# A change to a kernel

A Trainium2 kernel in Tile. Each change is traced through the code before it is run; then its result is given, and at the end why.

## The inputs

From the reference program:

~~~python
D_MODEL = 1024
BATCH = 1
SEQ = 256
DEPTH = 1
N_MIXERS = 4
RMS_EPS = 1e-6
N_MOD = 6
SB_HEADS = 16
SB_HEAD_DIM = D_MODEL // SB_HEADS
SB_QBLOCK = 128
GLA_HEADS = 4
GLA_DK = D_MODEL // (2 * GLA_HEADS)
GLA_DV = D_MODEL // GLA_HEADS
GLA_GATE_RANK = 16
GLA_GATE_TAU = 16.0
GLA_CHUNK = 64
GLA_IN = 2 * GLA_HEADS * GLA_DK + 2 * GLA_HEADS * GLA_DV + GLA_GATE_RANK
CONV_WIDTH = 3
DIL_PATTERNS = ((128, 1), (512, 4), (2048, 16))
DIL_GROUPS = len(DIL_PATTERNS)
DIL_HEADS = 8
DIL_HEAD_DIM = 64
DIL_QBLOCK = 128
MOE_GROUPS = 4
MOE_PER_GROUP = 8
MOE_EXPERTS = MOE_GROUPS * MOE_PER_GROUP
MOE_TOPK = 2
MOE_D_FF = D_MODEL // 2
MOE_BLOCK = 128
N_SB = (DEPTH + 3) // N_MIXERS
N_GLA = (DEPTH + 2) // N_MIXERS
N_CONV = (DEPTH + 1) // N_MIXERS
N_DIL = DEPTH // N_MIXERS
CHUNK = 64
M_HEADS = 4
M_HEAD_DIM = D_MODEL // M_HEADS
M_WIDTH = M_HEADS * M_HEAD_DIM
CONV_K = 4
SGU_BLOCK = 128
SGU_GROUPS = 4
SGU_WIDTH = D_MODEL
SGU_GROUP_DIM = SGU_WIDTH // SGU_GROUPS
def setup_inputs(seed=0):
    out = dict(first_inputs(seed))
    for name, value in second_inputs(seed + 1).items():
        if name != "x":
            out[name + "_2"] = value
    return out
def setup_inputs(seed=0):
    import zlib
    import numpy as np
    out = dict(_drawn_inputs(seed))
    spreads = {}
    factors = {'ada_b': 3.695,
     'norm_g': 4.145,
     'moe_b_grp': 8.0,
     'moe_b_exp': 8.0,
     'mlstm_conv_b_2': 8.0,
     'mlstm_b_igate_2': 200.0,
     'mlstm_head_norm_g_2': 4.508,
     'sgu_norm_g_2': 4.004,
     'sgu_norm_b_2': 30.099,
     'ffn2_norm_g_2': 3.111}
    for name, (base, spread) in spreads.items():
        noise = np.random.default_rng([zlib.crc32(name.encode()), seed]).standard_normal(out[name].shape)
        drawn = base * np.exp(spread * noise) if base else spread * noise
        out[name] = __import__('jax').numpy.asarray(drawn.astype(out[name].dtype))
    for name, factor in factors.items():
        out[name] = (out[name] * factor).astype(out[name].dtype)
    return out
~~~

## The kernel

This version passes the check below.

~~~python
from contextlib import ExitStack
import numpy as np
import concourse.bass as bass
import concourse.tile as tile
from concourse import mybir
from concourse._compat import with_exitstack
F32 = mybir.dt.float32
F32R = mybir.dt.float32r
BF16 = mybir.dt.bfloat16
I32 = mybir.dt.int32
AF = mybir.ActivationFunctionType
ALU = mybir.AluOpType
AX = mybir.AxisListType
PSUM = bass.MemoryType.PSUM
P = 128
D = 1024
T = 256
KT = D // P
NF = 2816 // P
NEG = -1.0e30
RMS_EPS = 1e-6
LN_EPS = 1e-5
RING = 13
PK_C, PK_G1, PK_AB, PK_G2, PK_F1, PK_MX, PK_F2 = 0, 8, 16, 32, 40, 48, 56
PK_CW, PK_CB, PK_BS, PK_RB, PK_BI = 64, 128, 144, 148, 149
PK_RW, PK_WS = 150, 150 + 288
PK_N = PK_WS + 512
KC_ID, KC_NT, KC_IO, KC_W8, KC_W4, KC_RT, KC_AM, KC_DM = 0, 128, 256, 288, 296, 300, 428, 812
KC_N = 1196
@with_exitstack
def tile_model(ctx: ExitStack, tc: tile.TileContext, a, out, dbg=None):
    nc = tc.nc
    cp = ctx.enter_context(tc.tile_pool(name="const", bufs=1))
    ring = ctx.enter_context(tc.tile_pool(name="ring", bufs=RING))
    ring2 = ctx.enter_context(tc.tile_pool(name="ring2", bufs=1))
    wsp = ctx.enter_context(tc.tile_pool(name="wsplit", bufs=3))
    hsp = ctx.enter_context(tc.tile_pool(name="hsplit", bufs=1))
    t4p = ctx.enter_context(tc.tile_pool(name="t4", bufs=5))
    t1p = ctx.enter_context(tc.tile_pool(name="t1", bufs=6))
    smp = ctx.enter_context(tc.tile_pool(name="small", bufs=4))
    pz = ctx.enter_context(tc.tile_pool(name="psz", bufs=2, space=PSUM))
    pg = ctx.enter_context(tc.tile_pool(name="psg", bufs=4, space=PSUM))
    V, S, G, PE = nc.vector, nc.scalar, nc.gpsimd, nc.tensor
    def dump(name, ap):
        if dbg is not None and name in dbg:
            nc.gpsimd.dma_start(dbg[name], ap)
    def w8(name, shape=(P, 2048), dt=F32):
        return ring.tile(list(shape), dt, tag="w", name=name)
    def t4(name, shape=(P, 1024), dt=F32):
        return t4p.tile(list(shape), dt, tag="t4", name=name)
    def t1(name, shape=(P, 256), dt=F32):
        return t1p.tile(list(shape), dt, tag="t1", name=name)
    def sm(name, shape, dt=F32):
        return smp.tile(list(shape), dt, tag=f"s{int(np.prod(shape[1:]))}", name=name)
    def zt(name):
        return pz.tile([P, 2, 512], F32, tag="z", name=name)
    def gt(name, shape=(P, 512)):
        return pg.tile(list(shape), F32, tag="g", name=name)
    def load(ap, name):
        t = w8(name, (P,) + tuple(ap.shape[1:]))
        nc.sync.dma_start(t, ap)
        return t
    def mm(o, l, r, start, stop, **kw):
        PE.matmul(o, l, r, start=start, stop=stop, **kw)
    x = cp.tile([P, 2, D], F32, name="x")
    pk = cp.tile([P, PK_N], F32, name="pk")
    kc = cp.tile([P, KC_RT], F32, name="kc")
    nc.sync.dma_start(pk[:, 0:PK_CW], a["pk"][:, 0:PK_CW])
    nc.sync.dma_start(kc, a["kc"][:, 0:KC_RT])
    nc.sync.dma_start(x, a["x"].rearrange("(t p) d -> p t d", p=P))
    G.dma_start(pk[:, PK_CW:PK_N], a["pk"][:, PK_CW:PK_N])
    ident = kc[:, KC_ID:KC_ID + P]
    ntri = kc[:, KC_NT:KC_NT + P]
    kcm = t4("kcm", (P, KC_N - KC_RT))
    G.dma_start(kcm, a["kc"][:, KC_RT:KC_N])
    kb = cp.tile([P, KC_N - KC_RT], BF16, name="kb")
    V.tensor_copy(kb, kcm)
    rtri = kb[:, 0:P]
    amask = kb[:, KC_AM - KC_RT:KC_AM - KC_RT + 384]
    dmask = kb[:, KC_DM - KC_RT:KC_DM - KC_RT + 384]
    identb = cp.tile([P, P], BF16, name="identb")
    V.tensor_copy(identb, ident)
    onesb = cp.tile([P, P], BF16, name="onesb")
    V.memset(onesb, 1.0)
    cond = cp.tile([P, KT], F32, name="cond")
    cond32 = cp.tile([P, KT, 32], F32, name="cond32")
    nones = cp.tile([P, P], F32, name="nones")
    V.memset(nones, -1.0)
    def rsqrt(v, n, name):
        i = sm(name + "_i", (P, n), I32)
        V.tensor_scalar(i, v.bitcast(I32), -0.5, 1597463007.0, ALU.mult, ALU.add)
        vh = sm(name + "_h", (P, n))
        V.tensor_scalar(vh, v, -0.5, None, ALU.mult)
        cur = i.bitcast(F32)
        q = sm(name + "_q", (P, n))
        y = sm(name + "_y", (P, n))
        for _ in range(3):
            V.tensor_tensor(q, cur, cur, ALU.mult)
            V.tensor_tensor(q, q, vh, ALU.mult)
            V.scalar_tensor_tensor(y, q, 1.5, cur, ALU.add, ALU.mult)
            cur = y
        return y
    def sumsq(src, dst, name):
        j = t4(name + "_j")
        S.activation(j, src, AF.Square, accum_out=dst)
    def rms_scale(src, name):
        ss = sm(name + "_ss", (P, 2))
        for tb in range(2):
            sumsq(src[:, tb, :], ss[:, tb:tb + 1], name)
        v = sm(name + "_v", (P, 2))
        V.tensor_scalar(v, ss, 1.0 / D, RMS_EPS, ALU.mult, ALU.add)
        return rsqrt(v, 2, name)
    def split_w(src, name):
        n = src.shape[1:]
        wr = wsp.tile([P] + list(n), F32R, tag="wr", name=name + "r")
        wl = wsp.tile([P] + list(n), F32R, tag="wl", name=name + "l")
        S.activation(wr, src, AF.Copy)
        V.tensor_tensor(wl, src, wr.bitcast(F32), ALU.subtract)
        return wr, wl
    def transposed(src, kt, name):
        t = gt(name, (P, T))
        for tb in range(2):
            PE.transpose(t[:, tb * P:(tb + 1) * P], src[:, tb, kt * P:(kt + 1) * P], ident)
        return t
    def split_h(dstr, dstl, t, kt, scale, bias, name):
        h = t1(name)
        if bias is None:
            S.activation(dstr[:, kt, :], t, AF.Identity, scale=scale)
            V.tensor_scalar(h, t, scale, None, ALU.mult)
        else:
            S.activation(dstr[:, kt, :], t, AF.Identity, scale=scale, bias=bias)
            V.tensor_scalar(h, t, scale, bias, ALU.mult, ALU.add)
        V.tensor_tensor(dstl[:, kt, :], h, dstr[:, kt, :].bitcast(F32), ALU.subtract)
    def h_tiles(name):
        return (hsp.tile([P, KT, T], F32R, tag="hr", name=name + "r"),
                hsp.tile([P, KT, T], F32R, tag="hl", name=name + "l"))
    def mm_feat(o, wr, wl, hr, hl):
        for k in range(KT):
            mm(o, wr[:, k, :], hr[:, k, :], k == 0, False)
            mm(o, wr[:, k, :], hl[:, k, :], False, False)
            mm(o, wl[:, k, :], hr[:, k, :], False, k == KT - 1)
    def mm_tok(o, xr, xl, wr, wl, start, stop):
        mm(o, xr, wr, start, False)
        mm(o, xr, wl, False, False)
        mm(o, xl, wr, False, stop)
    r1 = rms_scale(x, "rms1")
    xh = w8("xh1", (P, 2, D))
    for tb in range(2):
        V.tensor_scalar(xh[:, tb], x[:, tb], r1[:, tb:tb + 1], None, ALU.mult)
    xT = w8("xT", (P, KT, T))
    for k2 in range(4):
        t = gt(f"xT{k2}", (P, 2, T))
        for kk in range(2):
            for tb in range(2):
                k = 2 * k2 + kk
                PE.transpose(t[:, kk, tb * P:(tb + 1) * P], xh[:, tb, k * P:(k + 1) * P], ident)
        S.activation(xT[:, 2 * k2:2 * k2 + 2, :], t, AF.Copy)
    ins = S.activation(cond, pk[:, PK_C:PK_C + KT], AF.Silu)
    with tc.issue_after(ins.ins):
        set_exp = S.preload_act_table_set("natural_log_exp_and_others")
    V.tensor_copy(cond32, cond[:, :, None].to_broadcast([P, KT, 32]))
    mod1 = cp.tile([P, 2, KT], F32, name="mod1")
    sh1, sc1 = mod1[:, 0], mod1[:, 1]
    A1 = cp.tile([P, KT], F32, name="A1")
    h1r, h1l = h_tiles("h1")
    ada_b1 = pk[:, PK_AB:PK_AB + 16].rearrange("p (j c) -> p j c", j=2)
    def mod1_half(hf):
        ps = gt(f"mod1_ps{hf}")
        for k2 in range(4):
            w = load(a["ada1"][hf, k2], f"ada1_{hf}{k2}")
            for kk in range(2):
                for j in range(2):
                    g = 32 * (2 * kk + j)
                    c = 1024 * kk + 512 * j
                    mm(ps[g:g + 32, :], cond32[:, 2 * k2 + kk, :], w[:, c:c + 512], k2 == 0, k2 == 3)
        r = t4(f"mod1_{hf}", (P, 512))
        V.tensor_copy(r, ps)
        t = gt(f"mod1t{hf}", (P, 4, P))
        for c in range(4):
            PE.transpose(t[:, c, :], r[:, c * P:(c + 1) * P], ident)
        t = t.rearrange("p c (j r) -> p j c r", r=32)[:, :, :, 0]
        ks = slice(4 * hf, 4 * hf + 4)
        V.tensor_tensor(mod1[:, :, ks], t[:, 0:2], ada_b1[:, :, ks], ALU.add)
        V.tensor_tensor(mod1[:, :, ks], t[:, 2:4], mod1[:, :, ks], ALU.add)
        V.scalar_tensor_tensor(A1[:, ks], sc1[:, ks], 1.0, pk[:, PK_G1 + 4 * hf:PK_G1 + 4 * hf + 4], ALU.add, ALU.mult)
        for kt in range(4 * hf, 4 * hf + 4):
            split_h(h1r, h1l, xT[:, kt, :], kt, A1[:, kt:kt + 1], sh1[:, kt:kt + 1], f"h1_{kt}")
    v = w8("v", (P, 2, D))
    pv = [zt(f"v{tb}") for tb in range(2)]
    def values(kh):
        for hf in range(2):
            w = wv[kh][hf]
            for k2 in range(2):
                wr, wl = split_w(w[:, 2 * k2:2 * k2 + 2, :], f"wv{hf}{kh}{k2}")
                for kk in range(2):
                    k = 4 * kh + 2 * k2 + kk
                    for tb in range(2):
                        c = slice(tb * P, (tb + 1) * P)
                        mm_tok(pv[tb][:, hf, :], h1r[:, k, c], h1l[:, k, c], wr[:, kk, :], wl[:, kk, :],
                               k == 0, k == KT - 1)
    mod1_half(0)
    wv = [[load(a["sbv"][hf, 0], f"wv{hf}0") for hf in range(2)]]
    mod1_half(1)
    wv.append([load(a["sbv"][hf, 1], f"wv{hf}1") for hf in range(2)])
    values(0)
    values(1)
    for tb in range(2):
        S.activation(v[:, tb], pv[tb].rearrange("p h n -> p (h n)"), AF.Copy)
    dump("h1r", h1r.bitcast(F32))
    adab = t4("adab12", (P, 2, 512))
    for s in range(2):
        src = a["ada_b"]
        ap = bass.AP(tensor=src.tensor, offset=src.offset + 2048 * (s + 1), ap=[[512, 4], [0, 32], [1, 512]])
        G.dma_start(adab[:, s, :], ap)
    modT = cp.tile([P, 2, 4, 4], F32, name="modT")
    def mod_mm(ps, w, k):
        for j in range(4):
            mm(ps[32 * j:32 * j + 32, :], cond32[:, k, :], w[:, 512 * j:512 * j + 512], k == 0, k == KT - 1)
    def mod_end(s, ps):
        r = t4(f"mod{s}", (P, 512))
        V.tensor_tensor(r, ps, adab[:, s], ALU.add)
        t = gt(f"modt{s}", (P, 4, P))
        for c in range(4):
            PE.transpose(t[:, c, :], r[:, c * P:(c + 1) * P], ident)
        V.tensor_copy(modT[:, s], t.rearrange("p c (j r) -> p j c r", r=32)[:, :, :, 0])
        return r
    oTr = w8("oTr", (P, KT, T), F32R)
    oTl = w8("oTl", (P, KT, T), F32R)
    def attend(p, qT, kT):
        z = zt(f"z{p}")
        sp = t4(f"sp{p}", (P, 2, 384))
        hs = [(h, slice(64 * h, 64 * h + 64)) for h in range(2)]
        for h, r in hs:
            mm(z[:, h, 0:384], identb, amask, True, False)
        for h, r in hs:
            mm(z[:, h, 0:256], kT[r, 0:128], qT[r, 0:256], False, False)
        for h, r in hs:
            mm(z[:, h, 256:384], kT[r, 128:256], qT[r, 128:256], False, True)
        with tc.issue_after(set_exp.ins):
            S.activation(sp, z[:, :, 0:384], AF.Abs)
        S.activation(sp, sp, AF.Exp, scale=-1.0)
        S.activation(sp, sp, AF.Ln, bias=1.0)
        V.scalar_tensor_tensor(sp, z[:, :, 0:384], 0.0, sp, ALU.max, ALU.add)
        for h, r in hs:
            mm(z[:, h, 0:384], ntri, sp[:, h, :], False, False, skip_group_check=True)
            mm(z[:, h, 128:256], nones, sp[:, h, 256:384], False, True, skip_group_check=True)
        am = t4(f"am{p}", (P, 2, 384))
        S.activation(am, z[:, :, 0:384], AF.Exp)
        o = z[:, 0, 0:256]
        for h, r in hs:
            mm(o[r, :], v[:, 0, P * p + 64 * h:P * p + 64 * h + 64], am[:, h, 0:256], True, False)
        for h, r in hs:
            mm(o[r, 128:256], v[:, 1, P * p + 64 * h:P * p + 64 * h + 64], am[:, h, 256:384], False, True)
        S.activation(oTr[:, p, :], o, AF.Copy)
        V.tensor_tensor(oTl[:, p, :], o, oTr[:, p, :].bitcast(F32), ALU.subtract)
    mods, mps = [], None
    def mod_part(i):
        s, k = i // KT, i % KT
        nonlocal mps
        if k == 0:
            mps = gt(f"mod_ps{s}")
        mod_mm(mps, load(a["ada2"][s, k], f"ada2_{s}{k}"), k)
        if k == KT - 1:
            mods.append(mod_end(s, mps))
    pend = None
    for p in range(8):
        w = load(a["sbqk"][p], f"wqk{p}")
        qk = []
        for i in range(2):
            wr, wl = split_w(w[:, i], f"wqk{p}{i}")
            t = gt(f"qk{p}{i}", (P, T))
            mm_feat(t, wr, wl, h1r, h1l)
            d = t1(f"qkT{p}{i}")
            if i == 0:
                S.activation(d, t, AF.Copy, scale=0.125)
            else:
                V.tensor_copy(d, t)
            qk.append(d)
        if pend is not None:
            attend(*pend)
        pend = (p, *qk)
        mod_part(2 * p)
        mod_part(2 * p + 1)
    attend(*pend)
    dump("oTr", oTr.bitcast(F32))
    wo = [load(a["sbo"][c], f"wo{c}") for c in range(4)]
    sh2 = modT[:, 0, 2:4].rearrange("p j c -> p (j c)")
    sc2 = modT[:, 1, 0:2].rearrange("p j c -> p (j c)")
    A2 = cp.tile([P, KT], F32, name="A2")
    V.scalar_tensor_tensor(A2, sc2, 1.0, pk[:, PK_G2:PK_G2 + KT], ALU.add, ALU.mult)
    def row_bcast(r, j0, name):
        b = t4(name)
        for i in range(2):
            t = gt(f"{name}{i}")
            j = 32 * (j0 + i)
            mm(t, ident[:, j:j + 1].to_broadcast([P, P]), r, True, True)
            S.activation(b[:, i * 512:(i + 1) * 512], t, AF.Copy)
        return b
    g1b = row_bcast(mods[0], 0, "g1b")
    g2b = row_bcast(mods[1], 2, "g2b")
    y = [[gt(f"y{tb}{hf}") for hf in range(2)] for tb in range(2)]
    for c in range(4):
        for kk in range(2):
            p = 2 * c + kk
            wr, wl = split_w(wo[c][:, kk, :], f"wo{p}")
            for tb in range(2):
                ts = slice(tb * P, (tb + 1) * P)
                for hf in range(2):
                    cs = slice(hf * 512, (hf + 1) * 512)
                    mm_tok(y[tb][hf], oTr[:, p, ts], oTl[:, p, ts], wr[:, cs], wl[:, cs], p == 0, p == 7)
    for tb in range(2):
        for hf in range(2):
            cs = slice(hf * 512, (hf + 1) * 512)
            yg = t4(f"yg{tb}{hf}", (P, 512))
            V.tensor_tensor(yg, y[tb][hf], g1b[:, cs], ALU.mult)
            V.tensor_tensor(x[:, tb, cs], x[:, tb, cs], yg, ALU.add)
    dump("x1", x)
    if dbg is not None and "stop1" in dbg:
        return
    r2 = rms_scale(x, "rms2")
    xn = w8("xn", (P, 2, D))
    for tb in range(2):
        V.tensor_scalar(xn[:, tb], x[:, tb], r2[:, tb:tb + 1], None, ALU.mult)
    h2T = w8("h2T", (P, KT, T))
    lg = gt("lg", (36, T))
    for kt in range(KT):
        t = transposed(xn, kt, f"h2t{kt}")
        V.tensor_scalar(h2T[:, kt, :], t, A2[:, kt:kt + 1], sh2[:, kt:kt + 1], ALU.mult, ALU.add)
        mm(lg, pk[:, PK_RW + 36 * kt:PK_RW + 36 * (kt + 1)], h2T[:, kt, :], kt == 0, kt == KT - 1)
    lgs = t1("lgs", (36, T))
    V.tensor_scalar(lgs, lg, pk[0:36, PK_RB:PK_RB + 1], None, ALU.add)
    lt = gt("lt", (P, 2, 36))
    for tb in range(2):
        PE.transpose(lt[:, tb, :], lgs[:, tb * P:(tb + 1) * P], ident[0:36, 0:36])
    L = cp.tile([P, 2, 36], F32, name="L")
    V.tensor_copy(L, lt)
    dump("L", L)
    gl, el = L[:, :, 0:4], L[:, :, 4:36].rearrange("p t (g e) -> p t g e", g=4)
    def first_max(v_, n, w, name):
        m = sm(name + "_m", (P, 2))
        V.tensor_reduce(m, v_, AX.X, ALU.max)
        o = sm(name + "_o", (P, 2, n))
        V.tensor_tensor(o, v_, m[:, :, None].to_broadcast([P, 2, n]), ALU.is_equal)
        V.tensor_tensor(o, o, kc[:, None, w:w + n].to_broadcast([P, 2, n]), ALU.mult)
        q = sm(name + "_q", (P, 2))
        V.tensor_reduce(q, o, AX.X, ALU.max)
        V.tensor_tensor(o, o, q[:, :, None].to_broadcast([P, 2, n]), ALU.is_equal)
        return o, m
    def bc(v_, n):
        return v_[:, :, None].to_broadcast([P, 2, n])
    goh, gm = first_max(gl, 4, KC_W4, "grp")
    ge = sm("ge", (P, 2, 4))
    V.tensor_tensor(ge, gl, bc(gm, 4), ALU.subtract)
    S.activation(ge, ge, AF.Exp)
    pgrp = sm("pgrp", (P, 2))
    V.tensor_reduce(pgrp, ge, AX.X, ALU.add)
    V.reciprocal(pgrp, pgrp)
    big = sm("big", (P, 2, 4, 8))
    V.tensor_tensor(big, el, goh[:, :, :, None].to_broadcast([P, 2, 4, 8]), ALU.mult)
    ing = sm("ing", (P, 2, 8))
    V.tensor_reduce(ing, big.rearrange("p t g e -> p t e g"), AX.X, ALU.add)
    im = sm("im", (P, 2))
    V.tensor_reduce(im, ing, AX.X, ALU.max)
    pe = sm("pe", (P, 2, 8))
    V.tensor_tensor(pe, ing, bc(im, 8), ALU.subtract)
    S.activation(pe, pe, AF.Exp)
    ps_ = sm("psum", (P, 2))
    V.tensor_reduce(ps_, pe, AX.X, ALU.add)
    V.reciprocal(ps_, ps_)
    V.tensor_tensor(pe, pe, bc(ps_, 8), ALU.mult)
    o1, m1 = first_max(pe, 8, KC_W8, "top1")
    p2_ = sm("pe2", (P, 2, 8))
    V.scalar_tensor_tensor(p2_, o1, -2.0, pe, ALU.mult, ALU.add)
    o2, m2 = first_max(p2_, 8, KC_W8, "top2")
    den = sm("gden", (P, 2))
    V.tensor_tensor(den, m1, m2, ALU.add)
    V.reciprocal(den, den)
    V.tensor_tensor(den, den, pgrp, ALU.mult)
    g8 = sm("g8", (P, 2, 8))
    V.tensor_tensor(o1, o1, o2, ALU.add)
    V.tensor_tensor(g8, o1, pe, ALU.mult)
    V.tensor_tensor(g8, g8, bc(den, 8), ALU.mult)
    M = cp.tile([P, 2, 4, 8], F32, name="M")
    gM = cp.tile([P, 2, 4, 8], F32, name="gM")
    for tb in range(2):
        gb = goh[:, tb, :, None].to_broadcast([P, 4, 8])
        V.tensor_tensor(M[:, tb], gb, o1[:, tb, None, :].to_broadcast([P, 4, 8]), ALU.mult)
        V.tensor_tensor(gM[:, tb], gb, g8[:, tb, None, :].to_broadcast([P, 4, 8]), ALU.mult)
    dump("gM", gM)
    M = M.rearrange("p t g e -> p t (g e)")
    gM = gM.rearrange("p t g e -> p t (g e)")
    Mb = sm("Mb", (P, 2, 32), BF16)
    V.tensor_copy(Mb, M)
    pp = gt("pos", (P, 2, 32))
    mm(pp[:, 0, :], rtri, Mb[:, 0, :], True, True)
    mm(pp[:, 1, :], rtri, Mb[:, 1, :], True, False)
    mm(pp[:, 1, :], onesb, Mb[:, 0, :], False, True)
    pos = cp.tile([P, 2, 32], F32, name="posm")
    V.scalar_tensor_tensor(pos, pp, 1.0, M, ALU.add, ALU.mult)
    V.tensor_scalar(pos, pos, -1.0, None, ALU.add)
    iota = kc[:, KC_IO:KC_IO + 32]
    Pd = w8("Pd", (P, 2, 32, 32))
    for tb in range(2):
        V.tensor_tensor(Pd[:, tb], pos[:, tb, :, None].to_broadcast([P, 32, 32]),
                        iota[:, None, :].to_broadcast([P, 32, 32]), ALU.is_equal)
    for q in range(8):
        wgu = [[load(a["moe_gu"][q, k, i], f"gu{q}{k}{i}") for i in range(2)] for k in range(KT)]
        es = slice(4 * q, 4 * q + 4)
        xg = t4(f"xg{q}", (P, KT, P))
        for k4 in range(2):
            t = gt(f"xgp{q}{k4}", (P, 4, P))
            for kk in range(4):
                k = 4 * k4 + kk
                for tb in range(2):
                    mm(t[:, kk, :], xn[:, tb, k * P:(k + 1) * P], Pd[:, tb, es, :].rearrange("p e s -> p (e s)"),
                       tb == 0, tb == 1)
            for kk in range(4):
                k = 4 * k4 + kk
                if kk % 2:
                    S.activation(xg[:, k, :], t[:, kk, :], AF.Identity, scale=A2[:, k:k + 1], bias=sh2[:, k:k + 1])
                else:
                    V.tensor_scalar(xg[:, k, :], t[:, kk, :], A2[:, k:k + 1], sh2[:, k:k + 1], ALU.mult, ALU.add)
        gp = t1(f"gp{q}", (P, 2, 4, 32))
        for tb in range(2):
            V.tensor_tensor(gp[:, tb], Pd[:, tb, es, :], gM[:, tb, es, None].to_broadcast([P, 4, 32]), ALU.mult)
        ct = gt(f"ctp{q}", (P, T))
        for tb in range(2):
            PE.transpose(ct[:, tb * P:(tb + 1) * P], gp[:, tb].rearrange("p e s -> p (e s)"), ident)
        CT = t1(f"CT{q}")
        S.activation(CT, ct, AF.Copy)
        gu = zt(f"gu{q}")
        for k in range(KT):
            for i in range(2):
                for e in range(4):
                    r = slice(32 * e, 32 * e + 32)
                    mm(gu[r, i, :], xg[:, k, r], wgu[k][i][:, 512 * e:512 * e + 512], k == 0, k == KT - 1)
        H = t4(f"H{q}", (P, 512))
        S.activation(H, gu[:, 0, :], AF.Silu)
        V.tensor_tensor(H, H, gu[:, 1, :], ALU.mult)
        ht = gt(f"HTp{q}", (P, 4, P))
        for f in range(4):
            PE.transpose(ht[:, f, :], H[:, f * P:(f + 1) * P], ident)
        HT = t4(f"HT{q}", (P, 4, P))
        S.activation(HT, ht, AF.Copy)
        Y = [gt(f"Y{q}{i}") for i in range(2)]
        for f in range(4):
            for i in range(2):
                w = load(a["moe_d"][q, f, i], f"wd{q}{f}{i}")
                for e in range(4):
                    r = slice(32 * e, 32 * e + 32)
                    mm(Y[i][r, :], HT[:, f, r], w[:, 512 * e:512 * e + 512], f == 0, f == 3)
        for i in range(2):
            cs = slice(512 * i, 512 * i + 512)
            Yg = t4(f"Yg{q}{i}", (P, 512))
            V.tensor_tensor(Yg, Y[i], g2b[:, cs], ALU.mult)
            for tb in range(2):
                c = gt(f"cmb{q}{i}{tb}")
                mm(c, CT[:, tb * P:(tb + 1) * P], Yg, True, True)
                V.tensor_tensor(x[:, tb, cs], x[:, tb, cs], c, ALU.add)
    dump("x2", x)
    if dbg is not None and "stop2" in dbg:
        return
    def row(name):
        t = t4(name)
        src = a[name]
        G.dma_start(t, bass.AP(tensor=src.tensor, offset=src.offset, ap=[[0, P], [1, D]]))
        return t
    fg = row("final_g")
    ss = sm("ss3", (P, 2, 2))
    for tb in range(2):
        sumsq(x[:, tb], ss[:, 0, tb:tb + 1], f"x3a{tb}")
        V.tensor_tensor(x[:, tb], x[:, tb], fg, ALU.mult)
        sumsq(x[:, tb], ss[:, 1, tb:tb + 1], f"x3b{tb}")
    va = sm("va", (P, 2))
    V.tensor_scalar(va, ss[:, 0], 1.0 / D, RMS_EPS, ALU.mult, ALU.add)
    ra = rsqrt(va, 2, "ra")
    vb = sm("vb", (P, 2))
    V.tensor_tensor(vb, ra, ra, ALU.mult)
    V.tensor_tensor(vb, vb, ss[:, 1], ALU.mult)
    V.tensor_scalar(vb, vb, 1.0 / D, RMS_EPS, ALU.mult, ALU.add)
    rb = rsqrt(vb, 2, "rb")
    for tb in range(2):
        V.tensor_scalar(x[:, tb], x[:, tb], ra[:, tb:tb + 1], None, ALU.mult)
    dump("x3", x)
    def normed(r, gcol, name):
        xn_ = w8(name + "n", (P, 2, D))
        hr, hl = h_tiles(name)
        for tb in range(2):
            V.tensor_scalar(xn_[:, tb], x[:, tb], r[:, tb:tb + 1], None, ALU.mult)
        for kt in range(KT):
            t = transposed(xn_, kt, f"{name}t{kt}")
            split_h(hr, hl, t, kt, pk[:, gcol + kt:gcol + kt + 1], None, f"{name}_{kt}")
        return hr, hl
    def ffn(r, gcol, win, wout, name):
        hr, hl = normed(r, gcol, name)
        acc = [zt(f"{name}acc{tb}") for tb in range(2)]
        def inner(j):
            w = load(win[j], f"{name}wi{j}")
            ps = gt(f"{name}gu{j}", (P, 2, T))
            for i in range(2):
                wr, wl = split_w(w[:, i], f"{name}wi{j}{i}")
                mm_feat(ps[:, i, :], wr, wl, hr, hl)
            h = t1(f"{name}h{j}")
            S.activation(h, ps[:, 0, :], AF.Silu)
            V.tensor_tensor(h, h, ps[:, 1, :], ALU.mult)
            pr = t1(f"{name}pr{j}", (P, T), F32R)
            pl = t1(f"{name}pl{j}", (P, T), F32R)
            S.activation(pr, h, AF.Copy)
            V.tensor_tensor(pl, h, pr.bitcast(F32), ALU.subtract)
            return pr, pl
        def outer(j, pr, pl, w):
            wr, wl = split_w(w, f"{name}wo{j}")
            for tb in range(2):
                ts = slice(tb * P, (tb + 1) * P)
                for hf in range(2):
                    cs = slice(hf * 512, (hf + 1) * 512)
                    mm_tok(acc[tb][:, hf, :], pr[:, ts], pl[:, ts], wr[:, cs], wl[:, cs], j == 0, j == NF - 1)
        prev = None
        for j in range(NF):
            cur = inner(j)
            if prev is not None:
                outer(j - 1, *prev)
            if j % 2 == 0:
                wo_ = load(wout[j // 2], f"{name}wo{j}")
            prev = (*cur, wo_[:, j % 2])
        outer(NF - 1, *prev)
        for tb in range(2):
            for hf in range(2):
                cs = slice(hf * 512, (hf + 1) * 512)
                V.scalar_tensor_tensor(x[:, tb, cs], acc[tb][:, hf, :], 0.5, x[:, tb, cs], ALU.mult, ALU.add)
    ffn(rb, PK_F1, a["f1i"], a["f1o"], "fa")
    dump("x4", x)
    if dbg is not None and "stop3" in dbg:
        return
    hr, hl = normed(rms_scale(x, "rmsm"), PK_MX, "mx")
    qk = w8("qc", (P, KT, T)), w8("kc", (P, KT, T))
    for c in range(8):
        w = load(a["mixqk"][c], f"mqk{c}")
        for i in range(2):
            ft = 2 * c + i
            wr, wl = split_w(w[:, i], f"mqk{ft}")
            t = gt(f"mqk{ft}", (P, T))
            mm_feat(t, wr, wl, hr, hl)
            cv = t1(f"cv{ft}")
            cw = PK_CW + 4 * ft
            V.tensor_scalar(cv, t, pk[:, cw + 3:cw + 4], pk[:, PK_CB + ft:PK_CB + ft + 1], ALU.mult, ALU.add)
            for j in range(1, 4):
                V.scalar_tensor_tensor(cv[:, j:T], t[:, 0:T - j], pk[:, cw + 3 - j:cw + 4 - j], cv[:, j:T],
                                       ALU.mult, ALU.add)
            S.activation(qk[ft // KT][:, ft % KT, :], cv, AF.Silu)
    dump("qc", qk[0])
    w = t4("wif", (P, KT, P))
    nc.sync.dma_start(w, a["mixif"])
    wr, wl = split_w(w, "wif")
    gps = gt("gates", (P, T))
    mm_feat(gps, wr, wl, hr, hl)
    li = t1("li", (4, T))
    S.activation(li, gps[0:4, :], AF.Identity, bias=pk[0:4, PK_BI:PK_BI + 1])
    xf = t1("xf", (4, T))
    S.activation(xf, gps[32:36, :], AF.Identity, bias=pk[32:36, PK_BI:PK_BI + 1])
    lf = t1("lf", (4, T))
    S.activation(lf, xf, AF.Abs)
    S.activation(lf, lf, AF.Exp, scale=-1.0)
    S.activation(lf, lf, AF.Ln, bias=1.0)
    V.scalar_tensor_tensor(lf, xf, 0.0, lf, ALU.min, ALU.subtract)
    one4 = t1("one4", (4, T))
    V.memset(one4, 1.0)
    Fc = t1("Fc", (4, T))
    V.tensor_tensor_scan(Fc, one4, lf, 0.0, ALU.mult, ALU.add)
    GM = t4("GM", (4, 3, T))
    V.tensor_tensor(GM[:, 0], li, Fc, ALU.subtract)
    Mx = t1("Mx", (4, T))
    V.tensor_tensor_scan(Mx, GM[:, 0], GM[:, 0], 0.0, ALU.max, ALU.max)
    V.tensor_scalar(GM[:, 2], Mx, -1.0, None, ALU.mult)
    V.tensor_tensor(Mx, Mx, Fc, ALU.add)
    S.activation(GM[:, 1], Mx, AF.Exp, scale=-1.0)
    gt_ = gt("gtr", (P, 2, 2, 4))
    for i in range(2):
        for tb in range(2):
            PE.transpose(gt_[:, i, tb, :], GM[:, i, tb * P:(tb + 1) * P], ident[0:4, 0:4])
    GT = cp.tile([P, 2, 2, 4], F32, name="GT")
    V.tensor_copy(GT, gt_)
    def tok_half(wh, ps, name):
        for kh in range(2):
            w = load(wh[kh], f"{name}{kh}")
            for k2 in range(2):
                wr, wl = split_w(w[:, 2 * k2:2 * k2 + 2, :], f"{name}{kh}{k2}")
                for kk in range(2):
                    k = 4 * kh + 2 * k2 + kk
                    for tb in range(2):
                        c = slice(tb * P, (tb + 1) * P)
                        mm_tok(ps[tb], hr[:, k, c], hl[:, k, c], wr[:, kk, :], wl[:, kk, :], k == 0, k == KT - 1)
    vx = ring2.tile([P, 2, 4, 258], F32, tag="vx", name="vx")
    V.memset(vx[:, :, :, 256:258], 1.0)
    for hf in range(2):
        ps = [gt(f"mv{hf}{tb}") for tb in range(2)]
        tok_half(a["mixt"][hf], ps, f"mv{hf}")
        for tb in range(2):
            S.activation(vx[:, tb, 2 * hf:2 * hf + 2, 0:256], ps[tb].rearrange("p (h e) -> p h e", h=2), AF.Copy)
    hm = w8("hm", (P, 2, 4, 256))
    stt = cp.tile([P, 2, 4, 2], F32, name="hstat")
    for h in range(4):
        dm = gt(f"dm{h}", (P, 384))
        mm(dm, identb, dmask, True, False)
        sel = ident[0:4, h:h + 1].to_broadcast([4, P])
        mm(dm[:, 0:256], sel, GM[:, 2, :], False, False)
        mm(dm[:, 256:384], sel, GM[:, 2, 128:256], False, True)
        Dm = t4(f"Dm{h}", (P, 384))
        S.activation(Dm[:, 0:256], dm[:, 0:256], AF.Exp, bias=GT[:, 0, 0, h:h + 1])
        S.activation(Dm[:, 256:384], dm[:, 256:384], AF.Exp, bias=GT[:, 0, 1, h:h + 1])
        sc = gt(f"sc{h}", (P, 384))
        for i in range(2):
            mm(sc[:, 0:256], qk[1][:, 2 * h + i, 0:128], qk[0][:, 2 * h + i, :], i == 0, i == 1)
        for i in range(2):
            mm(sc[:, 256:384], qk[1][:, 2 * h + i, 128:256], qk[0][:, 2 * h + i, 128:256], i == 0, i == 1)
        pt = t4(f"pt{h}", (P, 384))
        V.scalar_tensor_tensor(pt, sc, 1.0 / 16, Dm, ALU.mult, ALU.mult)
        for tb in range(2):
            nu = gt(f"nu{h}{tb}", (P, 258))
            if tb == 0:
                mm(nu, pt[:, 0:128], vx[:, 0, h, :], True, True)
            else:
                mm(nu, pt[:, 128:256], vx[:, 0, h, :], True, False)
                mm(nu, pt[:, 256:384], vx[:, 1, h, :], False, True)
            dn = sm("dn", (P, 1))
            V.tensor_scalar(dn, nu[:, 256:257], -1.0, None, ALU.mult)
            V.scalar_tensor_tensor(dn, nu[:, 256:257], GT[:, 1, tb, h:h + 1], dn, ALU.max, ALU.max)
            V.reciprocal(dn, dn)
            V.tensor_scalar(hm[:, tb, h, :], nu[:, 0:256], dn, None, ALU.mult)
            st = sm("bst", (P, 6))
            V.bn_stats(st, hm[:, tb, h, :])
            V.bn_aggr(stt[:, tb, h, :], st)
    hv = sm("hv", (P, 8))
    V.tensor_scalar(hv, stt[:, :, :, 1].rearrange("p t h -> p (t h)"), LN_EPS, None, ALU.add)
    hrs = rsqrt(hv, 8, "hrs").rearrange("p (t h) -> p t h", t=2)
    for tb in range(2):
        for h in range(4):
            V.tensor_scalar(hm[:, tb, h, :], hm[:, tb, h, :], stt[:, tb, h, 0:1], hrs[:, tb, h:h + 1],
                            ALU.subtract, ALU.mult)
    hm = hm.rearrange("p t h e -> p t (h e)")
    hg = row("head_g")
    for tb in range(2):
        V.tensor_tensor(hm[:, tb], hm[:, tb], hg, ALU.mult)
    zv, zu = w8("zv", (P, 2, D)), w8("zu", (P, 2, D))
    for i, z_ in ((2, zv), (4, zu)):
        for hf in range(2):
            ps = [gt(f"mz{i}{hf}{tb}") for tb in range(2)]
            tok_half(a["mixt"][i + hf], ps, f"mz{i}{hf}")
            for tb in range(2):
                S.activation(z_[:, tb, hf * 512:(hf + 1) * 512], ps[tb], AF.Gelu)
        if i == 2:
            ng, nb = row("sgu_g"), row("sgu_b")
            zs = sm("zs", (P, 2, 2))
            for tb in range(2):
                st = sm("zst", (P, 2, 6))
                for hf in range(2):
                    V.bn_stats(st[:, hf, :], zv[:, tb, hf * 512:(hf + 1) * 512])
                V.bn_aggr(zs[:, tb, :], st.rearrange("p a b -> p (a b)"))
            zr = sm("zr", (P, 2))
            V.tensor_scalar(zr, zs[:, :, 1], LN_EPS, None, ALU.add)
            zr = rsqrt(zr, 2, "zrs")
            for tb in range(2):
                V.tensor_scalar(zv[:, tb], zv[:, tb], zs[:, tb, 0:1], zr[:, tb:tb + 1], ALU.subtract, ALU.mult)
                V.tensor_tensor(zv[:, tb], zv[:, tb], ng, ALU.mult)
                V.tensor_tensor(zv[:, tb], zv[:, tb], nb, ALU.add)
    wst = pk[:, PK_WS:PK_WS + 512].rearrange("p (g t) -> p g t", g=4)
    V.memset(wst[64:128, :, 0:64], 0.0)
    for tb in range(2):
        for g2 in range(2):
            ps = gt(f"sv{tb}{g2}")
            for gi in range(2):
                g_ = 2 * g2 + gi
                cs = slice(256 * g_, 256 * g_ + 256)
                mm(ps[:, 256 * gi:256 * gi + 256], wst[:, g_, :], zv[:, tb, cs], True, True)
                V.scalar_tensor_tensor(zu[:, tb, cs], ps[:, 256 * gi:256 * gi + 256],
                                       pk[:, PK_BS + g_:PK_BS + g_ + 1], zu[:, tb, cs], ALU.add, ALU.mult)
    dump("hs", zu)
    def gate(i, dst, name):
        for hf in range(2):
            ps = [gt(f"{name}{hf}{tb}") for tb in range(2)]
            tok_half(a["mixt"][i + hf], ps, f"{name}{hf}")
            cs = slice(hf * 512, (hf + 1) * 512)
            for tb in range(2):
                sg = t4(f"{name}s{hf}{tb}", (P, 512))
                S.activation(sg, ps[tb], AF.Sigmoid)
                V.tensor_tensor(dst[:, tb, cs], dst[:, tb, cs], sg, ALU.mult)
                yield hf, tb
    for _ in gate(6, hm, "mo"):
        pass
    dump("hm", hm)
    for _ in gate(8, hm, "mg"):
        pass
    mr, ml = w8("mr", (P, KT, T), F32R), w8("ml", (P, KT, T), F32R)
    for hf, tb in gate(10, zu, "ms"):
        cs = slice(hf * 512, (hf + 1) * 512)
        ks = slice(4 * hf, 4 * hf + 4)
        V.tensor_tensor(zu[:, tb, cs], zu[:, tb, cs], hm[:, tb, cs], ALU.add)
        t = gt(f"mT{hf}{tb}", (P, 4, P))
        for kk in range(4):
            PE.transpose(t[:, kk, :], zu[:, tb, (4 * hf + kk) * P:(4 * hf + kk + 1) * P], ident)
        ts = slice(tb * P, (tb + 1) * P)
        S.activation(mr[:, ks, ts], t, AF.Copy)
        V.tensor_tensor(ml[:, ks, ts], t, mr[:, ks, ts].bitcast(F32), ALU.subtract)
    acc = [zt(f"mo{tb}") for tb in range(2)]
    for c in range(4):
        w = load(a["mixo"][c], f"mwo{c}")
        for kk in range(2):
            k = 2 * c + kk
            wr, wl = split_w(w[:, kk, :], f"mwo{k}")
            for tb in range(2):
                ts = slice(tb * P, (tb + 1) * P)
                for hf in range(2):
                    cs = slice(hf * 512, (hf + 1) * 512)
                    mm_tok(acc[tb][:, hf, :], mr[:, k, ts], ml[:, k, ts], wr[:, cs], wl[:, cs], k == 0, k == KT - 1)
    for tb in range(2):
        V.tensor_tensor(x[:, tb], x[:, tb], acc[tb].rearrange("p h n -> p (h n)"), ALU.add)
    dump("x5", x)
    if dbg is not None and "stop4" in dbg:
        return
    ffn(rms_scale(x, "rmsf"), PK_F2, a["f2i"], a["f2o"], "fb")
    fn = row("final_norm_g")
    r = rms_scale(x, "rmso")
    for tb in range(2):
        V.scalar_tensor_tensor(x[:, tb], x[:, tb], r[:, tb:tb + 1], fn, ALU.mult, ALU.mult)
        nc.sync.dma_start(out[tb * P:(tb + 1) * P, :], x[:, tb])
def layouts(i):
    f = lambda n: np.ascontiguousarray(np.asarray(i[n]))
    cat = np.concatenate
    A = {}
    A["x"] = f("x")[0]
    colT = lambda vec: vec.reshape(-1, P).T
    pk = np.zeros((P, PK_N), np.float32)
    def put(c, m):
        pk[:m.shape[0], c:c + m.shape[1]] = m
    put(PK_C, colT(f("c")[0]))
    put(PK_G1, colT(f("norm_g")[0, 0]))
    put(PK_AB, colT(f("ada_b")[0, :2048]))
    put(PK_G2, colT(f("norm_g")[0, 1]))
    put(PK_F1, colT(f("ffn1_norm_g_2")[0]))
    put(PK_MX, colT(f("mix_norm_g_2")[0]))
    put(PK_F2, colT(f("ffn2_norm_g_2")[0]))
    put(PK_CW, f("mlstm_conv_w_2")[0].reshape(4, 16, P).transpose(2, 1, 0).reshape(P, 64))
    put(PK_CB, colT(f("mlstm_conv_b_2")[0]))
    put(PK_BS, f("sgu_b_s_2")[0].T)
    put(PK_RB, cat([f("moe_b_grp")[0], f("moe_b_exp")[0]])[:, None])
    pk[0:4, PK_BI] = f("mlstm_b_igate_2")[0]
    pk[32:36, PK_BI] = f("mlstm_b_fgate_2")[0]
    rw = cat([f("moe_w_grp")[0], f("moe_w_exp")[0]], axis=1)
    put(PK_RW, rw.reshape(KT, P, 36).transpose(1, 0, 2).reshape(P, 288))
    put(PK_WS, f("sgu_w_s_2")[0].transpose(2, 0, 1).reshape(P, 512))
    A["pk"] = pk
    kc = np.zeros((P, KC_N), np.float32)
    r, c = np.arange(P)[:, None], np.arange(P)[None, :]
    kc[:, KC_ID:KC_ID + P] = r == c
    kc[:, KC_NT:KC_NT + P] = -1.0 * (r >= c)
    kc[:, KC_IO:KC_IO + 32] = np.arange(32)
    kc[:, KC_W8:KC_W8 + 8] = np.arange(8, 0, -1)
    kc[:, KC_W4:KC_W4 + 4] = np.arange(4, 0, -1)
    kc[:, KC_RT:KC_RT + P] = r < c
    for b in (0, 256):
        kc[:, KC_AM + b:KC_AM + b + P] = NEG * (r >= c)
        kc[:, KC_DM + b:KC_DM + b + P] = NEG * (r > c)
    A["kc"] = kc
    A["ada_b"] = f("ada_b")[0]
    aw = f("ada_w")[0].reshape(KT, P, 3, 2048)
    A["ada1"] = f("ada_w")[0][:, :2048].reshape(4, 2, P, 2, 2, 512).transpose(4, 0, 2, 1, 3, 5).reshape(2, 4, P, 2048)
    A["ada2"] = aw[:, :, 1:].transpose(2, 0, 1, 3)
    w = f("sb_w_in")[0]
    A["sbv"] = w[:, 2048:].reshape(2, 4, P, 2, 512).transpose(3, 0, 2, 1, 4)
    A["sbqk"] = w[:, :2048].reshape(KT, P, 2, 8, P).transpose(3, 1, 2, 0, 4)
    A["sbo"] = f("sb_w_out")[0].reshape(4, 2, P, D).transpose(0, 2, 1, 3)
    gu = np.stack([f("moe_w_gate")[0], f("moe_w_up")[0]])
    A["moe_gu"] = gu.reshape(2, 8, 4, KT, P, 512).transpose(1, 3, 0, 4, 2, 5).reshape(8, KT, 2, P, 2048)
    A["moe_d"] = f("moe_w_down")[0].reshape(8, 4, 4, P, 2, 512).transpose(0, 2, 4, 3, 1, 5).reshape(8, 4, 2, P, 2048)
    for n in (1, 2):
        w = f(f"ffn{n}_w_in_2")[0]
        A[f"f{n}i"] = w.reshape(KT, P, 2, NF, P).transpose(3, 1, 2, 0, 4)
        A[f"f{n}o"] = f(f"ffn{n}_w_out_2")[0].reshape(NF // 2, 2, P, D).transpose(0, 2, 1, 3)
    w = f("w_mix_in_2")[0]
    A["mixqk"] = w[:, :2048].reshape(KT, P, 8, 2, P).transpose(2, 1, 3, 0, 4)
    wif = np.zeros((P, KT, P), np.float32)
    wif[:, :, 0:4] = w[:, 4096:4100].reshape(KT, P, 4).transpose(1, 0, 2)
    wif[:, :, 32:36] = w[:, 4100:4104].reshape(KT, P, 4).transpose(1, 0, 2)
    A["mixif"] = wif
    wt = cat([w[:, 2048:3072], w[:, 5128:6152], w[:, 4104:5128], w[:, 3072:4096], w[:, 6152:8200]], axis=1)
    A["mixt"] = wt.reshape(2, 4, P, 12, 512).transpose(3, 0, 2, 1, 4)
    A["mixo"] = f("w_mix_out_2")[0].reshape(4, 2, P, D).transpose(0, 2, 1, 3)
    A["final_g"] = f("final_g")
    A["head_g"] = f("mlstm_head_norm_g_2")[0]
    A["sgu_g"] = f("sgu_norm_g_2")[0]
    A["sgu_b"] = f("sgu_norm_b_2")[0]
    A["final_norm_g"] = f("final_norm_g_2")
    return {n: np.ascontiguousarray(m) for n, m in A.items()}
def kernel(**inputs):
    import concourse.bacc as bacc
    from concourse.bass_utils import run_bass_kernel_spmd
    arrays = layouts(inputs)
    nc = bacc.Bacc("TRN2", target_bir_lowering=False, num_devices=1)
    aps = {n: nc.dram_tensor(n, m.shape, mybir.dt.from_np(m.dtype), kind="ExternalInput").ap()
           for n, m in arrays.items()}
    out = nc.dram_tensor("out", (T, D), F32, kind="ExternalOutput").ap()
    with tile.TileContext(nc) as tc:
        tile_model(tc, aps, out)
    r = run_bass_kernel_spmd(nc, [arrays], core_ids=[0])
    return r.results[0]["out"].reshape(1, T, D)
~~~

## The check

Each version is built for the chip and then run in the instruction-level simulator with its race detector on. The run must end, and the outputs must be finite and agree with the reference within bounds. A version can fail by a data race, a semaphore race, a deadlock, NaN or inf, wrong values, a read of memory that it has not written, or a refusal by the build. The simulator fills memory that was never written with NaN and refuses most reads of bytes that still belong to an earlier tile. Tile gives a tile its slot at its first write; tiles of one tag take their slots in the order in which the code first writes them, while other ready work may be reordered; a deadlock over slots is found when the kernel is built. The race detector takes semaphore waits and drains, with what follows from them, as order. Queue order serves between TensorE's matmuls and transposes, except in the row-tile case below; on another engine it does not order a compute instruction's write after an earlier compute instruction's read, whatever the distance. It also counts as data races, when nothing orders them, two engines on one PSUM bank and 32-partition quadrant, reads included; two matmuls from different row tiles of one tiling mode into one bank and quadrant; and two Pool instructions in which different Q7 cores both read or both write the same 16 partitions, the cores being counted from each operand's start partition. A wait on an engine's compute instruction covers its earlier compute instructions. Most reads of SBUF or PSUM bytes last written under another tensor's name are refused, padding included.

## Change 1, to the kernel above

~~~diff
--- before.py
+++ after.py
@@ -399,20 +399,31 @@
     V.scalar_tensor_tensor(pos, pp, 1.0, M, ALU.add, ALU.mult)
     V.tensor_scalar(pos, pos, -1.0, None, ALU.add)
     iota = kc[:, KC_IO:KC_IO + 32]
-    Pd = w8("Pd", (P, 2, 32, 32))
-    for tb in range(2):
-        V.tensor_tensor(Pd[:, tb], pos[:, tb, :, None].to_broadcast([P, 32, 32]),
-                        iota[:, None, :].to_broadcast([P, 32, 32]), ALU.is_equal)
-    for q in range(8):
-        wgu = [[load(a["moe_gu"][q, k, i], f"gu{q}{k}{i}") for i in range(2)] for k in range(KT)]
+    gO = cp.tile([P, 2, 32], F32, name="gO")
+    V.scalar_tensor_tensor(gO, pos, 31.5, gM, ALU.is_gt, ALU.mult)
+    cnt = gt("cnt", (P, 32))
+    mm(cnt, onesb, Mb[:, 0, :], True, False)
+    mm(cnt, onesb, Mb[:, 1, :], False, True)
+    cmax = sm("cmax", (P, 1))
+    V.tensor_reduce(cmax, cnt, AX.X, ALU.max)
+    nover = cp.tile([P, 1], I32, name="nover")
+    V.tensor_scalar(nover, cmax, 32.5, 8.0, ALU.is_gt, ALU.mult)
+    def experts(q):
         es = slice(4 * q, 4 * q + 4)
+        eq = t1(f"eq{q}", (P, 2, 4, 32))
+        gp = t1(f"gp{q}", (P, 2, 4, 32))
+        for tb in range(2):
+            V.tensor_tensor(eq[:, tb], pos[:, tb, es, None].to_broadcast([P, 4, 32]),
+                            iota[:, None, :].to_broadcast([P, 4, 32]), ALU.is_equal)
+        for tb in range(2):
+            V.tensor_tensor(gp[:, tb], eq[:, tb], gM[:, tb, es, None].to_broadcast([P, 4, 32]), ALU.mult)
         xg = t4(f"xg{q}", (P, KT, P))
         for k4 in range(2):
             t = gt(f"xgp{q}{k4}", (P, 4, P))
             for kk in range(4):
                 k = 4 * k4 + kk
                 for tb in range(2):
-                    mm(t[:, kk, :], xn[:, tb, k * P:(k + 1) * P], Pd[:, tb, es, :].rearrange("p e s -> p (e s)"),
+                    mm(t[:, kk, :], xn[:, tb, k * P:(k + 1) * P], eq[:, tb].rearrange("p e s -> p (e s)"),
                        tb == 0, tb == 1)
             for kk in range(4):
                 k = 4 * k4 + kk
@@ -420,9 +431,6 @@
                     S.activation(xg[:, k, :], t[:, kk, :], AF.Identity, scale=A2[:, k:k + 1], bias=sh2[:, k:k + 1])
                 else:
                     V.tensor_scalar(xg[:, k, :], t[:, kk, :], A2[:, k:k + 1], sh2[:, k:k + 1], ALU.mult, ALU.add)
-        gp = t1(f"gp{q}", (P, 2, 4, 32))
-        for tb in range(2):
-            V.tensor_tensor(gp[:, tb], Pd[:, tb, es, :], gM[:, tb, es, None].to_broadcast([P, 4, 32]), ALU.mult)
         ct = gt(f"ctp{q}", (P, T))
         for tb in range(2):
             PE.transpose(ct[:, tb * P:(tb + 1) * P], gp[:, tb].rearrange("p e s -> p (e s)"), ident)
@@ -431,9 +439,10 @@
         gu = zt(f"gu{q}")
         for k in range(KT):
             for i in range(2):
+                w = load(a["moe_gu"][q, k, i], f"gu{q}{k}{i}")
                 for e in range(4):
                     r = slice(32 * e, 32 * e + 32)
-                    mm(gu[r, i, :], xg[:, k, r], wgu[k][i][:, 512 * e:512 * e + 512], k == 0, k == KT - 1)
+                    mm(gu[r, i, :], xg[:, k, r], w[:, 512 * e:512 * e + 512], k == 0, k == KT - 1)
         H = t4(f"H{q}", (P, 512))
         S.activation(H, gu[:, 0, :], AF.Silu)
         V.tensor_tensor(H, H, gu[:, 1, :], ALU.mult)
@@ -457,6 +466,46 @@
                 c = gt(f"cmb{q}{i}{tb}")
                 mm(c, CT[:, tb * P:(tb + 1) * P], Yg, True, True)
                 V.tensor_tensor(x[:, tb, cs], x[:, tb, cs], c, ALU.add)
+    def overflow():
+        nv = nc.values_load(nover[0:1, 0:1], min_val=0, max_val=8)
+        with tc.For_i(0, nv, 1) as qi:
+            go = sm("go", (P, 2, 4))
+            V.tensor_copy(go, gO[:, :, bass.ds(qi * 4, 4)])
+            V.tensor_copy(pos[:, :, 0:1], pos[:, :, 0:1])
+            hT = hsp.tile([P, KT, T], F32, tag="hr", name="ov_h")
+            for kt in range(KT):
+                t = transposed(xn, kt, f"ov_t{kt}")
+                V.tensor_scalar(hT[:, kt, :], t, A2[:, kt:kt + 1], sh2[:, kt:kt + 1], ALU.mult, ALU.add)
+            for e in range(4):
+                y = [zt(f"ov_y{e}{tb}") for tb in range(2)]
+                for f in range(4):
+                    c0 = 512 * e + P * f
+                    w = hsp.tile([P, 2, KT, P], F32, tag="hl", name=f"ov_w{e}{f}")
+                    for i in range(2):
+                        nc.sync.dma_start(w[:, i], a["moe_gu"][bass.ds(qi, 1), :, i, :, c0:c0 + P]
+                                          .rearrange("o k p c -> p (o k) c"))
+                    wd = t4(f"ov_d{e}{f}", (P, 2, 512))
+                    nc.sync.dma_start(wd, a["moe_d"][bass.ds(qi, 1), f, :, :, 512 * e:512 * e + 512]
+                                      .rearrange("o h p c -> p (o h) c"))
+                    ps = gt(f"ov_g{e}{f}", (P, 2, T))
+                    for i in range(2):
+                        for k in range(KT):
+                            mm(ps[:, i, :], w[:, i, k, :], hT[:, k, :], k == 0, k == KT - 1)
+                    h = t1(f"ov_h{e}{f}")
+                    S.activation(h, ps[:, 0, :], AF.Silu)
+                    V.tensor_tensor(h, h, ps[:, 1, :], ALU.mult)
+                    for tb in range(2):
+                        for hf in range(2):
+                            mm(y[tb][:, hf, :], h[:, tb * P:(tb + 1) * P], wd[:, hf, :], f == 0, f == 3)
+                for tb in range(2):
+                    yg = t4(f"ov_yg{e}{tb}")
+                    V.scalar_tensor_tensor(yg, y[tb].rearrange("p h n -> p (h n)"), go[:, tb, e:e + 1], g2b,
+                                           ALU.mult, ALU.mult)
+                    V.tensor_tensor(x[:, tb], x[:, tb], yg, ALU.add)
+    for q in range(8):
+        experts(q)
+        if q == 3:
+            overflow()
     dump("x2", x)
     if dbg is not None and "stop2" in dbg:
         return
~~~

### Trace

1. The diff, hunk by hunk.
- Hunk 1: removes `Pd` (ring tag "w") and the hoisted `wgu` loads. Adds `gO` [P,2,32] and `nover` [P,1] I32 in `cp`, `cnt` (PSUM tag "g"), `cmax` (tag s1). The loop body becomes `experts(q)`, with `eq` and `gp` in tag "t1".
- Hunk 2: the gather matmul reads `eq[:, tb]` in place of `Pd[:, tb, es, :]`.
- Hunk 3: removes the later `gp` block.
- Hunk 4: each `moe_gu` load moves into the k, i loop.
- Hunk 5: adds `overflow()`: `values_load`, a `tc.For_i(0, nv, 1)` loop using tags s8, "hr", "hl", "t4", "t1", "g", "z". It is called after `experts(3)`.

2. New routing operands. `cnt` takes two bf16 matmuls, `True, False` then `False, True`, into its own bank. Every partition holds the token count per expert. `V.tensor_reduce(cmax, cnt, ...)` has one PSUM input. `nover = (cmax > 32.5) * 8.0` gives 0 or 8, exact in I32 and inside `min_val=0, max_val=8`. `pos` equals the running count where M is 1 and -1 elsewhere, so `pos > 31.5` marks the 33rd and later tokens of an expert. A largest count of 33 gives `pos` 32 and also trips `32.5`; the two thresholds agree. `gO` is fully written before `go` reads it.

3. Does the loop run on these inputs? 256 tokens × 2 picks over 32 experts average 16 per expert. The passing version has only 32 positions per expert (`iota` is `arange(32)`) and drops any token above them, yet matches the reference. That points to no count above 32, so `nv` = 0 and `gO` = 0. The loop is still built, so its slots and operands count.

4. `eq` and `gp`. `eq[:, tb]` compares `pos[:, tb, es]` with `iota`, the same values as `Pd[:, tb, es, :]`. For q=0, es = 0:4; for q=7, es = 28:32, inside 32. Each tile is 2·4·32·4 = 1024 bytes, the size of `t1` (P,256) fp32. Per q the tag sees `eq`, `gp`, `CT`: three tiles of six slots. `eq` ends at the gather matmuls, `gp` at the `ct` transposes, `CT` at the `cmb` matmuls. For q=1, `eq1`, `gp1`, `CT1` fit beside those of q=0; `eq2` needs only a q=0 tile, whose readers come earlier in the code. No cycle forms.

5. Ring tag "w", 13 slots. `xn` is held through the whole expert phase; `h2T` ends at the `lg` matmuls; `Pd` is gone. Each of the 16 gate/up loads is read by four matmuls into `gu` directly after it. Can prefetched loads starve `gu`? The loads of q fill at most 12 slots and the first is released by matmuls that need `xg` (tag t4) and `gu` (tag z), neither a ring tile. The `moe_d` loads are written after all 16. The ring drains in code order.

6. Slots held across the loop, at the end of `experts(3)`. A dynamic loop cannot release a tile that is read again after it, so those tiles are lost to the body.
- "t4" (5): `kcm`, `adab`, `mods[0]`, `mods[1]`, `g1b` have had their last reads. `g2b` stays, read by q=4..7. Four slots remain.
- "hr", "hl" (1 each): `h1r`, `h1l` are last read in the `sbqk` loop; the next users come from `normed` after the experts. Both are free.
- "z" (2), "g" (4), "t1" (6): `gu3`, `Y`, `cmb`, `CT3` all finish inside `experts(3)`.
- s8: `ge` and `goh` are dead once `M` and `gM` are built, so `go` gets a slot.

7. Slots inside the body. `hT` is 8·256·4 = 8192 bytes, and `w` is 2·8·128·4 = 8192 bytes, each equal to the present tag size; `wd` and `yg` are 4096 bytes. No SBUF pool grows but `cp`, by about 300 bytes. For e=0, f=0: `w` takes "hl", `ps` takes one bank (2·256 fp32), `y[0]`, `y[1]` take both "z" slots. For f=1, `w` needs "hl" back, which follows the 16 matmuls of f=0. `wd` prefetch can fill the four free t4 slots with f=0..3; `yg00` is written next in tag order and needs `wd00` released by the f=0 matmuls, which do not depend on `yg`. For e=1, `y` needs the "z" slots that the `yg` instructions of e=0 release; `wd10` stands behind `yg00`, `yg01` in tag order. e=3 ends the same way, with nothing held at the back edge.

8. Accumulation in the body. `ps[:, 0]` closes at k=7 before `ps[:, 1]` starts in the same bank. The Trainium skill, "PSUM — Partial Sum Buffer", states that a first matmul clears the written bits and not the data, so half 0 survives, and nothing accumulates onto it later. `y[tb][:, hf, :]` is one bank per (tb, hf), opened at f=0 and closed at f=3. All these matmuls use 128 contraction rows, so no two row tiles meet.

9. Indices and layouts. `moe_gu[q,k,i]` is [P, 4 experts × 512]; `c0` runs from 0 to 512·3+128·3 = 1920, ending at 2048. `w[:, i, k, :]` is [d, 128 ff columns], `hT[:, k, :]` is [d, 256 tokens], so `ps` is [ff, tokens]. `moe_d[q,f,hf,p,512e:]` matches `wd[:, hf, :]`. `ds(qi*4, 4)` at qi=7 ends at 32. The gate is a fp32 [P,1] pointer, `y` is the one PSUM input of 1024 columns, `g2b` starts at partition 0. The DMAs are fp32 to fp32 on the sync queue, with contiguous runs of 512 and 2048 bytes and 1024 descriptors at most. The sum is correct for either value of `nv`, since additions to `x` commute.

10. The self-copy `V.tensor_copy(pos[:, :, 0:1], pos[:, :, 0:1])`. Source and destination coincide exactly: two elements per partition, each rewritten with itself, under the name `pos`. `eq4`..`eq7` read `pos` after the loop and depend on that write through the tile's access history. Its VectorE neighbours, the `go` copy and the `hT` writes, touch other tiles.

11. Bytes reused by name. `hT` and `w` are fully written before their first reads in each trip, and `hr`, `hl` of `normed` are rewritten for all eight kt. With zero trips, no tile written only inside the loop is read outside it.

12. Ordering at the loop edges. `x`, `xn`, `A2`, `modT`, `g2b` are written before the loop and `x` is updated after it. These waits are generated by Tile, and the lines that lower `values_load`, the register-held offsets and a zero-trip loop are not printed, so they are not guessed at.

13. Weighing. No printed line gives a slot cycle, an unwritten read or a wrong index. The riskiest new access is the loop's use of single-slot "hr" and "hl" and of both "z" slots between `experts(3)` and `experts(4)`; it is closed by `h1r`, `h1l` ending at `mm_feat(t, wr, wl, h1r, h1l)` and `gu3` ending at the `H` product. The remaining risk is a build refusal of the dynamic operands. The forecast is a pass.

Verdict before the run: it passes the check (chance of passing: 66 in 100).

### Result

The version passed the check.

## Why change 1 passed

A near version deadlocked:

~~~text
DeadlockException: Deadlock detected!
Tile ov_h_2435 (needed by I-2421, BassTileLoopBlock from kernel.py::473) is waiting for a slot of tag 'w' of pool 'ring' (bufs=13); only 9 of that tag's slots are held (by gu400_2391, gu401_2393, gu410_2395, gu411_2397, gu420_2399, gu421_2401, gu430_2403, gu431_2405, xn_1418), but this control-flow block can't start until as many are free as its body uses.
If the tiles on a line above must be live at the same time, raise bufs= for their tag or give some of them another tag.
  line 855, in kernel: with tile.TileContext(nc) as tc:
~~~

From that version to this one:

~~~diff
--- before.py
+++ after.py
@@ -409,7 +409,5 @@
     nover = cp.tile([P, 1], I32, name="nover")
     V.tensor_scalar(nover, cmax, 32.5, 8.0, ALU.is_gt, ALU.mult)
-    def load_gu(q, k):
-        return [load(a["moe_gu"][q, k, i], f"gu{q}{k}{i}") for i in range(2)]
-    def experts(q, wgu):
+    def experts(q):
         es = slice(4 * q, 4 * q + 4)
         eq = t1(f"eq{q}", (P, 2, 4, 32))
@@ -441,9 +439,9 @@
         gu = zt(f"gu{q}")
         for k in range(KT):
-            w2 = wgu[k] if k < len(wgu) else load_gu(q, k)
             for i in range(2):
+                w = load(a["moe_gu"][q, k, i], f"gu{q}{k}{i}")
                 for e in range(4):
                     r = slice(32 * e, 32 * e + 32)
-                    mm(gu[r, i, :], xg[:, k, r], w2[i][:, 512 * e:512 * e + 512], k == 0, k == KT - 1)
+                    mm(gu[r, i, :], xg[:, k, r], w[:, 512 * e:512 * e + 512], k == 0, k == KT - 1)
         H = t4(f"H{q}", (P, 512))
         S.activation(H, gu[:, 0, :], AF.Silu)
@@ -474,5 +472,6 @@
             go = sm("go", (P, 2, 4))
             V.tensor_copy(go, gO[:, :, bass.ds(qi * 4, 4)])
-            hT = w8("ov_h")[:, 0:KT * T].rearrange("p (k t) -> p k t", k=KT)
+            V.tensor_copy(pos[:, :, 0:1], pos[:, :, 0:1])
+            hT = hsp.tile([P, KT, T], F32, tag="hr", name="ov_h")
             for kt in range(KT):
                 t = transposed(xn, kt, f"ov_t{kt}")
@@ -482,5 +481,5 @@
                 for f in range(4):
                     c0 = 512 * e + P * f
-                    w = w8(f"ov_w{e}{f}", (P, 2, KT, P))
+                    w = hsp.tile([P, 2, KT, P], F32, tag="hl", name=f"ov_w{e}{f}")
                     for i in range(2):
                         nc.sync.dma_start(w[:, i], a["moe_gu"][bass.ds(qi, 1), :, i, :, c0:c0 + P]
@@ -504,10 +503,7 @@
                                            ALU.mult, ALU.mult)
                     V.tensor_tensor(x[:, tb], x[:, tb], yg, ALU.add)
-    ahead = []
     for q in range(8):
-        experts(q, ahead)
-        ahead = []
+        experts(q)
         if q == 3:
-            ahead = [load_gu(q + 1, k) for k in range(4)]
             overflow()
     dump("x2", x)
~~~

The rule as the message puts it: this control-flow block can't start until as many slots of the tag are free as its body uses.

The near version took `hT = w8("ov_h")` and `w = w8(f"ov_w{e}{f}", ...)` from ring tag "w": 1 + 16 = 17 body tiles. Before `overflow()` it ran `ahead = [load_gu(q + 1, k) for k in range(4)]`, eight loads whose readers stand in `experts(4)`, after the loop. With `xn`, these are the nine holders that the message lists. Four of 13 slots stayed free, fewer than the block asked for (the message does not print the number), and no holder could be released before the loop ended.

This version takes no ring tile in the body: `hT = hsp.tile([P, KT, T], F32, tag="hr", ...)` and `w = hsp.tile([P, 2, KT, P], F32, tag="hl", ...)`. The earlier holders `h1r` and `h1l` end at `mm_feat(t, wr, wl, h1r, h1l)`, and `normed` writes the next ones after the experts. The prefetch is also gone, and a self-copy of `pos` is added in the body; none of these changes is run alone.

Tags "t4" and "t1" remain shared with the surrounding code. `g2b` crosses the loop, leaving four of five "t4" slots, and the build accepted that. The body likely ran zero trips, so its values stay untested.

The trace in hindsight. Steps 6 and 7 decided it: "hr", "hl" and "z" are free at loop entry, and the body takes no ring tile.

Step 1 miscounts: it lists five hunks, but the diff prints four, and the gather matmul's change to `eq[:, tb]` stands in the first. Nothing later rests on that numbering.

Step 10 claims a dependence that is not supported: the self-copy writes column 0 of `pos` for each `tb`, while `eq4`..`eq7` read columns 16 to 31, and no printed line shows that Tile's access history joins the two. The pass does not settle it.

Step 6 reasoned from tiles held across the loop but never tested the entry rule of the message against "t4", where the body names 16 + 8 = 24 tiles and `g2b` leaves four slots; the pass settles that for the build. Step 3's `nv` = 0 was an inference from the earlier pass, and the result does not decide it. Step 12 rested on unprinted lowering; the result settles that `values_load`, the register-held offsets and the loop build, and that the run ends in the simulator. Behaviour on the chip is not run.

To carry over. When a change adds a `tc.For_i` block, list for each tag its body uses the tiles written before the block and read in it or after it, prefetched loads included, and count the slots left. The block starts only when enough slots of that tag are free, even if it may run zero trips.
